# A change to a kernel

A Trainium2 kernel in Tile for eight cores. Each change is traced through the code before it is run; then its result is given, and at the end why.

## The inputs

From the reference program:

~~~python
D_MODEL = 1024
BATCH = 1
SEQ = 2048
DEPTH = 2
N_META = 16
BLOCK = 128
META_PAD = BLOCK - N_META
HEAD_DIM = 64
ROPE_THETA = 10000.0
NORM_EPS = 1e-6
NEG_INF = -1e30
SWA_HEADS = D_MODEL // (2 * HEAD_DIM)
SWA_KV_HEADS = SWA_HEADS // 4
SWA_GROUP = SWA_HEADS // SWA_KV_HEADS
SWA_WINDOW = 128
SWA_WIDTH = SWA_HEADS * HEAD_DIM
SWA_KV_WIDTH = SWA_KV_HEADS * HEAD_DIM
CONV_CHANNELS = D_MODEL // 2
CONV_WIDTH = 31
CONV_LN_EPS = 1e-5
SB_HEADS = D_MODEL // HEAD_DIM
SB_WIDTH = SB_HEADS * HEAD_DIM
AB_SPLITS = (SWA_WIDTH, SWA_KV_WIDTH, SWA_KV_WIDTH, SWA_WIDTH, 2 * CONV_CHANNELS, CONV_CHANNELS)
AB_IN = sum(AB_SPLITS)
AB_MIX = SWA_WIDTH + CONV_CHANNELS
SB_SPLITS = (SB_WIDTH, SB_WIDTH, SB_WIDTH, SB_WIDTH)
SB_IN = sum(SB_SPLITS)
N_EVEN = (DEPTH + 1) // 2
N_ODD = DEPTH // 2
kernel_name = "hybrid_swa_conformer_stickbreaking_trunk"
_drawn_inputs = setup_float32
def setup_float32(seed: int = 0) -> dict:
    key = jax.random.key(0)
    ks = jax.random.split(key, 16)
    f32 = jnp.float32
    nrm = lambda k, s: jax.random.normal(k, s, dtype=f32)
    return {
        "x": nrm(ks[0], (BATCH, SEQ, D_MODEL)),
        "meta_tokens": nrm(ks[1], (N_META, D_MODEL)),
        "ab_pre_norm": 1.0 + 0.05 * nrm(ks[2], (N_EVEN, D_MODEL)),
        "ab_w_in": nrm(ks[3], (N_EVEN, D_MODEL, AB_IN)) * D_MODEL ** -0.5,
        "ab_sinks": nrm(ks[4], (N_EVEN, SWA_HEADS)),
        "ab_conv_w": nrm(ks[5], (N_EVEN, CONV_WIDTH, CONV_CHANNELS)) * CONV_WIDTH ** -0.5,
        "ab_conv_b": 0.02 * nrm(ks[6], (N_EVEN, CONV_CHANNELS)),
        "ab_conv_ln_g": 1.0 + 0.05 * nrm(ks[7], (N_EVEN, CONV_CHANNELS)),
        "ab_conv_ln_b": 0.02 * nrm(ks[8], (N_EVEN, CONV_CHANNELS)),
        "ab_w_pw2": nrm(ks[9], (N_EVEN, CONV_CHANNELS, CONV_CHANNELS)) * CONV_CHANNELS ** -0.5,
        "ab_w_out": nrm(ks[10], (N_EVEN, AB_MIX, D_MODEL)) * AB_MIX ** -0.5,
        "ab_post_norm": 1.0 + 0.05 * nrm(ks[11], (N_EVEN, D_MODEL)),
        "sb_pre_norm": 1.0 + 0.05 * nrm(ks[12], (N_ODD, D_MODEL)),
        "sb_w_in": nrm(ks[13], (N_ODD, D_MODEL, SB_IN)) * D_MODEL ** -0.5,
        "sb_w_out": nrm(ks[14], (N_ODD, SB_WIDTH, D_MODEL)) * SB_WIDTH ** -0.5,
        "sb_post_norm": 1.0 + 0.05 * nrm(ks[15], (N_ODD, D_MODEL)),
    }
def setup_float32(seed=0):
    import zlib
    import numpy as np
    out = dict(_drawn_inputs(seed))
    spreads = {}
    factors = {'ab_sinks': 8.0, 'ab_conv_ln_b': 3.337}
    for name, (base, spread) in spreads.items():
        noise = np.random.default_rng([zlib.crc32(name.encode()), seed]).standard_normal(out[name].shape)
        drawn = base * np.exp(spread * noise) if base else spread * noise
        out[name] = __import__('jax').numpy.asarray(drawn.astype(out[name].dtype))
    for name, factor in factors.items():
        out[name] = (out[name] * factor).astype(out[name].dtype)
    return out
def setup_inputs():
    return {k: jnp.asarray(v).astype(jnp.bfloat16) for k, v in setup_float32(0).items()}
~~~

## The kernel

This version passes the check below. Parts that the changes do not touch are left out, as marked.

~~~python
from contextlib import ExitStack
import numpy as np
import ml_dtypes
import concourse.bass as bass
import concourse.tile as tile
from concourse import mybir
from concourse.kernels.custom_comms.mesh import tile_mesh_allgather_device
from concourse.libnrt import PhysicalAddress
from concourse.replica_groups import get_dma_mask_from_physical, logical_to_physical_core_id
F32 = mybir.dt.float32
BF = mybir.dt.bfloat16
I32 = mybir.dt.int32
ACT = mybir.ActivationFunctionType
ALU = mybir.AluOpType
AX = mybir.AxisListType
GROUPS = [list(range(8))]
NEG = -1e30
LEFT = 2.0 ** -36
def input_shard_spec():
    return {}
def _consts():
    bf = ml_dtypes.bfloat16
# ... lines 23 to 25 left out
    for r in range(8):
        pos = np.concatenate([16 + 256 * r - 128 + np.arange(384), np.arange(16)]).astype(np.float64)
        ang = inv[:, None] * pos[None, :]
        rope[r, :, 0] = np.tile(np.cos(ang), (4, 1))
        rope[r, :, 1] = np.tile(np.sin(ang), (4, 1))
# ... lines 31 to 64 left out
def _peer(arm, rank):
    phys = logical_to_physical_core_id(arm.logical - arm.logical % 8 + rank)
    return PhysicalAddress.from_phys(phys), get_dma_mask_from_physical(arm.pa.phys, phys)
def _engines_from(arm, rank):
    phys = logical_to_physical_core_id(arm.logical - arm.logical % 8 + rank)
    return bin(get_dma_mask_from_physical(phys, arm.pa.phys)).count("1")
def kernel(tc, ins, outs):
    nc = tc.nc
    out = outs[0]
    C = _consts()
# ... lines 75 to 77 left out
    POOL, SP = mybir.EngineType.Pool, mybir.EngineType.SP
    gath_in = nc.dram_tensor("gath_in", [2, 128, 1024], BF)
    gath = nc.dram_tensor("gath", [9, 2, 128, 1024], BF)
    cwdram = nc.dram_tensor("cwdram", [4, 8, 512], BF)
    ubd = [nc.dram_tensor("ubd%d" % j, [256, 336], BF) for j in range(2)]
    import contextlib
    with contextlib.ExitStack() as st:
        cpool = st.enter_context(tc.sbuf_pool(name="const", bufs=1))
        keep = st.enter_context(tc.sbuf_pool(name="keep", bufs=1))
        psA = st.enter_context(tc.psum_pool(name="psA", bufs=2))
        psB = st.enter_context(tc.psum_pool(name="psB", bufs=1))
        psT = st.enter_context(tc.psum_pool(name="psT", bufs=1))
        l0 = contextlib.ExitStack()
        xp = l0.enter_context(tc.sbuf_pool(name="xp", bufs=1))
        xin = xp.tile([128, 3, 1024], BF, name="xin")
        xm = xp.tile([16, 1024], BF, name="xm")
# ... lines 94 to 97 left out
        packa = cpool.tile([128, 304], BF, name="packa")
        nc.scalar.dma_start(out=packa[:], in_=cd["packa"][:, :])
        ident, rotT, cmask, mm = packa[:, 0:128], packa[:, 128:256], packa[:, 256:288], packa[0:16, 288:304]
        vecs = cpool.tile([28, 128], BF, name="vecs")
# ... lines 102 to 105 left out
        sink = cpool.tile([128, 8], BF, name="sink")
# ... lines 107 to 111 left out
        wq = win.tile([128, 8, 768], BF, name="wq")
        wglu = win.tile([128, 8, 1024], BF, name="wglu")
        wga = win.tile([128, 8, 512], BF, name="wga")
        wgb = win.tile([128, 8, 512], BF, name="wgb")
        packb = cpool.tile([128, 1474], BF, name="packb")
# ... lines 117 to 122 left out
        cwr = cpool.tile([128, 4, 32], BF, name="cwr")
        nc.sync.dma_start(out=wga[:], in_=w_in_d[:, :, 768:1280])
        nc.sync.dma_start(out=wgb[:], in_=w_in_d[:, :, 2304:2816])
        wpw = w0.tile([128, 4, 512], BF, name="wpw")
        wo0 = w0.tile([128, 8, 1024], BF, name="wo0")
        gpost = cpool.tile([128, 2, 1024], BF, name="gpost")
        w1d = ins["sb_w_in"][0].rearrange("(c p) n -> p c n", p=128)
        mhalf = cpool.tile([128, 4], F32, name="mhalf")
        nc.gpsimd.memset(mhalf[:], -0.5)
        onesb = cpool.tile([128, 128], BF, name="onesb")
        nc.vector.memset(onesb[:], 1.0)
        onesf = cpool.tile([128, 128], F32, name="onesf")
        identf = cpool.tile([128, 128], F32, name="identf")
        flag = cpool.tile([128, 2], F32, name="flag")
        kT1 = keep.tile([128, 3, 8, 128], BF, name="kT1")
        v1 = keep.tile([128, 3, 1024], BF, name="v1")
        mtu = keep.tile([128, 8, 16], BF, name="mtu")
        mt = keep.tile([128, 8, 128], BF, name="mt")
        vec = cpool.tile([128, 28], F32, name="vec")
        GAB, CB, LG, LB, GSB = 0, 8, 12, 16, 20
        def rstd_of(dst, ss, n, p=128):
            t = keep.tile([128, 4], F32, name="rs_tmp", tag="rs_tmp", bufs=4)
            nc.vector.tensor_scalar(t[:p, :n], ss, 1.0 / 1024, 1e-6, ALU.mult, ALU.add)
            nc.gpsimd.tensor_tensor(dst, t[:p, :n], mhalf[:p, :n], ALU.pow)
        a0 = l0.enter_context(tc.sbuf_pool(name="a0", bufs=1))
        hnT = a0.tile([128, 8, 400], BF, name="hnT")
        sq = a0.tile([128, 1024], BF, name="sq")
        ss0 = a0.tile([128, 4], F32, name="ss0")
        rs0 = a0.tile([128, 4], F32, name="rs0")
        nc.vector.memset(ss0[:], 1.0)
        def proj(ps, w, col, t0, t1, rhs=hnT):
            for c in range(8):
                nc.tensor.matmul(ps, w(c, col), rhs[:, c, t0:t1], start=(c == 0), stop=(c == 7))
        def w_lin(t):
            return lambda c, col: t[:, c, col:col + 128]
        qT = a0.tile([128, 4, 272], BF, name="qT")
        kT = a0.tile([128, 2, 400], BF, name="kT")
        def rope_out(dst, ps, t0, t1, n):
            qb = a0.tile([128, 400], BF, name="qb", tag="qb", bufs=2)
            nc.scalar.copy(qb[:, :n], ps)
            ps2 = psB.tile([128, 512], F32, name="ps2", tag="b")
            nc.tensor.matmul(ps2[:, :n], rotT, qb[:, :n], start=True, stop=True)
            t1_ = a0.tile([128, 400], BF, name="r1", tag="r1", bufs=2)
            t2_ = a0.tile([128, 400], BF, name="r2", tag="r2", bufs=2)
            nc.vector.tensor_tensor(t1_[:, :n], qb[:, :n], rope[:, 0, t0:t1], ALU.mult)
            nc.vector.tensor_tensor(t2_[:, :n], ps2[:, :n], rope[:, 1, t0:t1], ALU.mult)
            nc.vector.tensor_tensor(dst, t1_[:, :n], t2_[:, :n], ALU.add)
        ub = a0.tile([128, 4, 336], BF, name="ub")
        nc.vector.memset(ub[:, :, 286:316], 0.0)
        nc.vector.memset(ub[:, :, 332:336], 0.0)
        xs4 = a0.tile([128, 16, 330], BF, name="xs4")
        def f_q(i):
            ps = psA.tile([128, 512], F32, name="psq", tag="a")
            proj(ps[:, :272], w_lin(wq), 128 * i, 128, 400)
            rope_out(qT[:, i, :], ps[:, :272], 128, 400, 272)
        v0 = a0.tile([128, 4, 128], BF, name="v0")
        wkd = a0.tile([128, 8, 2, 2, 64], BF, name="wkd")
        xt = [(xin[:, 1, :], 128, 128), (xin[:, 2, :], 128, 256), (xm[:], 16, 384), (xin[:, 0, :], 128, 0)]
        ET = mybir.EngineType
        with tc.manual_schedule(engines={ET.PE, ET.DVE, ET.Pool, ET.Activation, ET.SP}):
            vps = psT.tile([128, 152], BF, name="vps", tag="t")
# ... lines 184 to 188 left out
            def x_out(i, tp):
                t, p, c0 = xt[i]
                nc.vector.tensor_tensor(hnT[:, 0:5, c0:c0 + p], tp[:, 0:5, :p], vec[:, GAB:GAB + 5].unsqueeze(2).to_broadcast([128, 5, p]), ALU.mult)
                for c in range(5, 8):
                    nc.scalar.activation(hnT[:, c, c0:c0 + p], tp[:, c, :p], ACT.Copy, scale=vec[:, GAB + c:GAB + c + 1])
            prev = None
            for i, (t, p, c0) in enumerate(xt):
                xn = a0.tile([128, 1024], BF, name="xn", tag="xn", bufs=2)
                nc.vector.tensor_scalar(xn[:p, :], t, rs0[:p, i:i + 1], None, ALU.mult)
                tp = psA.tile([128, 8, 128], BF, name="tp", tag="a")
# ... lines 199 to 203 left out
            x_out(3, prev)
            nc.gpsimd.tensor_copy(wkd[:, :, :, 0, :], wq[:, :, 512:640].rearrange("p c (k d) -> p c k d", k=2))
            nc.vector.tensor_copy(wkd[:, :, :, 1, :], wq[:, :, 512:640].rearrange("p c (k d) -> p c k d", k=2))
            f_q(0)
            for k in range(2):
                ps = psA.tile([128, 512], F32, name="psk", tag="a")
                proj(ps[:, :400], lambda c, kk: wkd[:, c, kk].rearrange("p a d -> p (a d)"), k, 0, 400)
                rope_out(kT[:, k, :], ps[:, :400], 0, 400, 400)
            ps = psA.tile([128, 512], F32, name="psv", tag="a")
            for t in range(4):
                p = 128 if t < 3 else 16
                for c in range(8):
                    nc.tensor.matmul(ps[:p, 128 * t:128 * t + 128], hnT[:, c, 128 * t:128 * t + p], wq[:, c, 640:768], start=(c == 0), stop=(c == 7))
            nc.scalar.copy(v0[:, 0:3, :], ps[:, 0:384].rearrange("p (t d) -> p t d", t=3))
            nc.scalar.copy(v0[:16, 3, :], ps[:16, 384:512])
            for o, (k, n) in list(zip(vo, vl))[1:]:
                nc.scalar.dma_start(out=vecs[o:o + n, :], in_=ins[k][0, :].rearrange("(c p) -> c p", p=128))
# ... lines 221 to 226 left out
            for j, k in enumerate(("ab_post_norm", "sb_post_norm")):
                nc.sync.dma_start(out=gpost[:, j, :], in_=ins[k][0, :].partition_broadcast(128))
            nc.gpsimd.memset(onesf[:], 1.0)
            nc.gpsimd.memset(kT1[:, 0], 0.0)
            nc.gpsimd.memset(v1[:, 0], 0.0)
            nc.gpsimd.memset(mt[:], 0.0)
            nc.gpsimd.tensor_copy(identf[:], ident)
            nc.gpsimd.tensor_copy(flag[:], packb[:, 1344:1346])
        def f_vec():
            vps = psT.tile([128, 152], BF, name="vps", tag="t")
            nc.tensor.transpose(vps[:, 0:28], vecs[:], ident[0:28, 0:28])
            nc.vector.tensor_copy(vec[:, 8:28], vps[:, 8:28])
        def f_glu(i):
            psb = psA.tile([128, 512], F32, name="psgb", tag="a")
            proj(psb[:, :302], w_lin(wglu), 512 + 128 * i, 98, 400)
            tb = a0.tile([128, 302], BF, name="tb", tag="tb", bufs=2)
            nc.scalar.activation(tb[:], psb[:, :302], ACT.Tanh, scale=0.5)
            psa = psA.tile([128, 512], F32, name="psga", tag="a")
# ... lines 245 to 255 left out
        ga = a0.tile([128, 4, 272], BF, name="ga")
        gb = a0.tile([128, 4, 272], BF, name="gb")
        def f_gate(w, g, i):
            ps = psA.tile([128, 512], F32, name="psg", tag="a")
            proj(ps[:, :272], w_lin(w), 128 * i, 128, 400)
            tg = a0.tile([128, 272], BF, name="tg", tag="tg", bufs=2)
            nc.scalar.activation(tg[:], ps[:, :272], ACT.Tanh, scale=0.5)
            nc.vector.scalar_tensor_tensor(g[:, i, :], tg[:], 1.0, ps[:, :272], ALU.add, ALU.mult)
        mixT = a0.tile([128, 8, 272], BF, name="mixT")
        nsink = cpool.tile([128, 8], F32, name="nsink")
        nc.vector.tensor_scalar(nsink[:], sink[:], -1.0, None, ALU.mult)
        state = {}
        def at_a(i, qb):
# ... lines 269 to 272 left out
            sc = psB.tile([128, 2, 512], F32, name="sc", tag="b2", bufs=2)
            for h in range(2):
                r = slice(64 * h, 64 * h + 64)
                nc.tensor.matmul(sc[:np_, h, 0:16], qT[r, i, q0:q0 + np_], kT[r, kv, 384:400], start=True, stop=(qb < 2), skip_group_check=True)
                if qb < 2:
                    nc.tensor.matmul(sc[:, h, 16:272], qT[r, i, q0:q0 + 128], kT[r, kv, q0:q0 + 256], start=True, stop=False, skip_group_check=True)
            for h in range(2):
                if qb < 2:
                    nc.tensor.matmul(sc[:, h, 16:272], ident, m0[:, qb, 16:272], start=False, stop=True, skip_group_check=True)
                else:
                    nc.tensor.matmul(sc[:16, h, 0:16], ident[0:16, 0:16], mm, start=False, stop=True, skip_group_check=True)
            nm = a0.tile([128, 2], F32, name="nm", tag="nm", bufs=3)
            nc.vector.tensor_reduce(nm[:np_], sc[:np_, :, 0:nk], AX.X, ALU.max, negate=True)
            m_ = a0.tile([128, 2], F32, name="m_", tag="m_", bufs=3)
            ns = nsink[:np_, 2 * i:2 * i + 2]
            nc.vector.scalar_tensor_tensor(m_[:np_], nm[:np_], 0.125, ns, ALU.mult, ALU.min)
            p_ = a0.tile([128, 2, 272], BF, name="p_", tag="p_", bufs=3)
            rsum = a0.tile([128, 4], F32, name="rsum", tag="rsum", bufs=3)
            dsk = a0.tile([128, 2], F32, name="dsk", tag="dsk", bufs=3)
# ... lines 292 to 296 left out
            rd = a0.tile([128, 2], F32, name="rd", tag="rd", bufs=3)
# ... lines 298 to 301 left out
        def at_b(i, qb):
            p_ = state[i, qb]
            np_ = 128 if qb < 2 else 16
            tp = psT.tile([128, 2, 3, 128], BF, name="tpp", tag="t")
            pT = a0.tile([128, 2, 3, 128], BF, name="pT", tag="pT", bufs=2)
            for h in range(2):
                nc.tensor.transpose(tp[:16, h, 0, :np_], p_[:np_, h, 0:16], ident[:np_, :np_])
                if qb < 2:
                    nc.tensor.transpose(tp[:, h, 1, :], p_[:, h, 16:144], ident)
                    nc.tensor.transpose(tp[:, h, 2, :], p_[:, h, 144:272], ident)
            nc.scalar.copy(pT[:16, :, 0, :np_], tp[:16, :, 0, :np_])
            if qb < 2:
                nc.vector.tensor_copy(pT[:, :, 1:3, :], tp[:, :, 1:3, :])
            state[i, qb] = pT
        def at_c(i, qb):
            pT = state.pop((i, qb))
            vr = slice(64 * (i // 2), 64 * (i // 2) + 64)
            np_ = 128 if qb < 2 else 16
            q0 = 128 * qb
            o = psB.tile([128, 512], F32, name="o0", tag="b")
            for h in range(2):
                r = slice(64 * h, 64 * h + 64)
                nc.tensor.matmul(o[r, 0:np_], v0[0:16, 3, vr], pT[:16, h, 0, :np_], start=True, stop=(qb == 2))
                if qb < 2:
                    nc.tensor.matmul(o[r, 0:128], v0[:, qb, vr], pT[:, h, 1, :], start=False, stop=False)
                    nc.tensor.matmul(o[r, 0:128], v0[:, qb + 1, vr], pT[:, h, 2, :], start=False, stop=True)
            nc.vector.scalar_tensor_tensor(mixT[:, i, q0:q0 + np_], o[:, 0:np_], 0.5, ga[:, i, q0:q0 + np_], ALU.mult, ALU.mult)
        yb = a0.tile([128, 4, 272], BF, name="yb")
        cws = a0.tile([128, 8, 16], F32, name="cws")
        cwd = a0.tile([128, 16, 8, 32], BF, name="cwd")
        def f_cw():
            tpw = psT.tile([128, 128], BF, name="tpw", tag="t")
            nc.tensor.transpose(tpw[:], cwr[:].rearrange("p s c -> p (s c)"), ident)
            nc.scalar.copy(cws[:].rearrange("p q g -> p (q g)"), tpw[:])
            nc.gpsimd.memset(cws[96:128, 7, :], 0.0)
        def f_cwd(i):
            nc.gpsimd.tensor_tensor(
                cwd[:, 4 * i:4 * i + 4],
                cmask.unsqueeze(1).unsqueeze(1).to_broadcast([128, 4, 8, 32]),
                cws[:].rearrange("p q g -> p g q")[:, 4 * i:4 * i + 4].unsqueeze(3).to_broadcast([128, 4, 8, 32]), ALU.mult)
        def f_conv(i):
            ps = psA.tile([128, 512], F32, name="psc", tag="a")
            for q in range(8):
                for g in range(4):
                    nc.tensor.matmul(ps[32 * g:32 * g + 32, :302], cwd[:, 4 * i + g, q, :], xs4[:, 4 * i + g, 4 * q:4 * q + 302], start=(q == 0), stop=(q == 7), skip_group_check=True, tile_position=(0, 32 * g))
            nc.scalar.activation(yb[:, i, 0:256], ps[:, 0:256], ACT.Identity, bias=vec[:, CB + i:CB + i + 1])
            nc.scalar.activation(yb[:, i, 256:272], ps[:, 286:302], ACT.Identity, bias=vec[:, CB + i:CB + i + 1])
        mean = a0.tile([128, 272], BF, name="mean")
        xc = a0.tile([128, 4, 272], BF, name="xc")
        sqc = a0.tile([128, 4, 272], BF, name="sqc")
        c2 = a0.tile([128, 4, 272], BF, name="c2")
        def f_ln1():
            mps = psA.tile([128, 512], F32, name="mps", tag="a")
            for i in range(4):
                nc.tensor.matmul(mps[:, :272], onesb[:], yb[:, i, :], start=(i == 0), stop=(i == 3))
            nc.scalar.activation(mean[:], mps[:, :272], ACT.Copy, scale=1.0 / 512)
            nc.vector.tensor_tensor(xc[:], yb[:], mean[:].unsqueeze(1).to_broadcast([128, 4, 272]), ALU.subtract)
            nc.vector.tensor_tensor(sqc[:], xc[:], xc[:], ALU.mult)
        def f_ln2():
            vps2 = psB.tile([128, 512], F32, name="vps2", tag="b")
# ... lines 362 to 365 left out
            var = a0.tile([128, 4], F32, name="var")
            nc.gpsimd.memset(var[:], 1.0)
            nc.vector.tensor_scalar(var[:, 0:2], vps2[:, 0:2], 1.0 / 512, 1e-5, ALU.mult, ALU.add)
            nc.vector.tensor_scalar(var[:16, 2:3], vps2[:16, 2:3], 1.0 / 512, 1e-5, ALU.mult, ALU.add)
            rv = a0.tile([128, 4], F32, name="rv")
            nc.gpsimd.tensor_tensor(rv[:, 0:3], var[:, 0:3], mhalf[:, 0:3], ALU.pow)
            rb = psA.tile([128, 512], F32, name="rb", tag="a")
            for t in range(3):
                p = 128 if t < 2 else 16
                dg = a0.tile([128, 128], F32, name="dg", tag="dg", bufs=2)
                nc.vector.tensor_scalar(dg[:p, :p], identf[:p, :p], rv[:p, t:t + 1], None, ALU.mult)
                nc.tensor.matmul(rb[:, 128 * t:128 * t + p], onesf[:p, :], dg[:p, :p], start=True, stop=True)
            state["rb"] = rb
        def f_ln3():
            rb = state["rb"]
            nc.vector.tensor_tensor(xc[:], xc[:], rb[:, 0:272].unsqueeze(1).to_broadcast([128, 4, 272]), ALU.mult)
            for i in range(4):
                nc.vector.tensor_scalar(xc[:, i, :], xc[:, i, :], vec[:, LG + i:LG + i + 1], vec[:, LB + i:LB + i + 1], ALU.mult, ALU.add)
            for i in range(2):
                nc.scalar.activation(sqc[:, 2 * i:2 * i + 2], xc[:, 2 * i:2 * i + 2], ACT.Tanh, scale=0.5)
                nc.vector.scalar_tensor_tensor(c2[:, 2 * i:2 * i + 2], sqc[:, 2 * i:2 * i + 2], 1.0, xc[:, 2 * i:2 * i + 2], ALU.add, ALU.mult)
        def f_ln4():
            for j in range(4):
                ps = psA.tile([128, 512], F32, name="psp", tag="a")
                for i in range(4):
                    nc.tensor.matmul(ps[:, :272], wpw[:, i, 128 * j:128 * j + 128], c2[:, i, :], start=(i == 0), stop=(i == 3))
                nc.vector.scalar_tensor_tensor(mixT[:, 4 + j, :], ps[:, :272], 0.25, gb[:, j, :], ALU.mult, ALU.mult)
        ys = {}
        def wout0(t, cs):
            p = 128 if t < 2 else 16
            if t not in ys:
                ys[t] = psB.tile([128, 2, 512], F32, name="y", tag="b2", bufs=2)
            for n in range(2):
                for c in cs:
                    nc.tensor.matmul(ys[t][:p, n, :], mixT[:, c, 128 * t:128 * t + p], wo0[:, c, 512 * n:512 * n + 512], start=(c == 0), stop=(c == 7), skip_group_check=True)
        units = [(i, qb) for i in range(4) for qb in (0, 1, 2)]
        F = lambda f, *a: (lambda: f(*a))
# ... lines 403 to 427 left out
        wl1 = st.enter_context(tc.sbuf_pool(name="wl1", bufs=1, side="right", reuse_waits="tile"))
        w1 = [wl1.tile([128, 8, 1024], BF, name="w1_%d" % j) for j in range(3)]
        for j in (1, 0, 2):
            nc.sync.dma_start(out=w1[j][:], in_=w1d[:, :, 1024 * j:1024 * (j + 1)])
        wout0(1, range(4))
        f_ln4()
        wout0(0, range(4))
        h1 = keep.tile([128, 2, 1024], F32, name="h1")
        h1nT = keep.tile([128, 8, 256], BF, name="h1nT")
        st1 = keep.tile([128, 16], F32, name="st1")
        hds = {}
        def n_a(t):
            p = 128 if t < 2 else 16
            y = ys[t][:p].rearrange("p a b -> p (a b)")
            sqt = a0.tile([128, 1024], BF, name="sqt", tag="sqt", bufs=2)
            nc.scalar.activation(sqt[:p], y, ACT.Square, accum_out=st1[:p, 4 * t:4 * t + 1])
            rstd_of(st1[:p, 4 * t + 1:4 * t + 2], st1[:p, 4 * t:4 * t + 1], 1, p)
        def n_b(t):
            p = 128 if t < 2 else 16
            y = ys[t][:p].rearrange("p a b -> p (a b)")
            yg = a0.tile([128, 1024], F32, name="yg", tag="yg", bufs=2)
            if t == 2:
                hds[2] = a0.tile([16, 1024], F32, name="hm")
            hd, xs = (h1[:, t, :], xin[:, 1 + t, :]) if t < 2 else (hds[2][:], xm[:])
            hds[t] = hd
            sqt = a0.tile([128, 1024], BF, name="sqt", tag="sqt", bufs=2)
            s2 = a0.tile([128, 2], F32, name="s2", tag="s2", bufs=2)
            for n in range(2):
                cs = slice(512 * n, 512 * n + 512)
                nc.vector.scalar_tensor_tensor(yg[:p, cs], y[:, cs], st1[:p, 4 * t + 1:4 * t + 2], gpost[:p, 0, cs], ALU.mult, ALU.mult)
                nc.vector.tensor_tensor(hd[:, cs], yg[:p, cs], xs[:, cs], ALU.add)
                nc.scalar.activation(sqt[:p, cs], hd[:, cs], ACT.Square, accum_out=s2[:p, n:n + 1])
            nc.vector.tensor_tensor(st1[:p, 4 * t + 2:4 * t + 3], s2[:p, 0:1], s2[:p, 1:2], ALU.add)
            rstd_of(st1[:p, 4 * t + 3:4 * t + 4], st1[:p, 4 * t + 2:4 * t + 3], 1, p)
        def n_c(t):
            p = 128 if t < 2 else 16
            hn = a0.tile([128, 1024], BF, name="hn", tag="hn", bufs=2)
            rs = st1[:p, 4 * t + 3:4 * t + 4]
            nc.scalar.activation(hn[:p, 0:512], hds[t][:, 0:512], ACT.Copy, scale=rs)
            nc.vector.tensor_scalar(hn[:p, 512:1024], hds[t][:, 512:1024], rs, None, ALU.mult)
            tp = psT.tile([128, 8, 128], BF, name="tp1", tag="t")
            for c in range(8):
                nc.tensor.transpose(tp[:, c, :p], hn[:p, 128 * c:128 * c + 128], ident[:p, :p])
            k = 3 if t < 2 else 0
            dst = h1nT[:, :, 128 * t:128 * t + 128] if t < 2 else mtu[:]
            nc.vector.tensor_tensor(dst[:, k:8], tp[:, k:8, :p], vec[:, GSB + k:GSB + 8].unsqueeze(2).to_broadcast([128, 8 - k, p]), ALU.mult)
            for c in range(k):
                nc.scalar.activation(dst[:, c], tp[:, c, :], ACT.Copy, scale=vec[:, GSB + c:GSB + c + 1])
        wout0(1, range(4, 8))
        n_a(1)
        wout0(0, range(4, 8))
        n_a(0)
        n_b(1)
        n_b(0)
        n_c(1)
        n_c(0)
        wout0(2, range(8))
        n_a(2)
        n_b(2)
        n_c(2)
        nc.vector.tensor_scalar(mt[:, :, 112:128], mtu[:], flag[:, 1:2], None, ALU.mult)
        l0.close()
        wl3 = st.enter_context(tc.sbuf_pool(name="wl3", bufs=1))
        wg1 = wl3.tile([128, 8, 1024], BF, name="wg1")
        nc.sync.dma_start(out=wg1[:], in_=w1d[:, :, 3072:4096])
        wo1 = wl3.tile([128, 8, 1024], BF, name="wo1")
        nc.sync.dma_start(out=wo1[:], in_=ins["sb_w_out"][0].rearrange("(c p) n -> p c n", p=128))
        a1 = st.enter_context(tc.sbuf_pool(name="a1", bufs=1))
        qT1 = a1.tile([128, 8, 256], BF, name="qT1")
        gT1 = a1.tile([128, 8, 256], BF, name="gT1")
        one_c = a1.tile([128, 4, 257], BF, name="one_c")
        nc.gpsimd.memset(one_c[:], 0.0)
        nc.gpsimd.memset(one_c[:, :, 256:257], 1.0)
        wts = []
        for b in range(3):
            wt = a1.tile([128, 4, 257], F32, name="wt%d" % b)
            nc.gpsimd.memset(wt[:, :, 256:257], 0.0)
            wts.append(wt)
        def kown(i, t):
            ps = psA.tile([128, 512], F32, name="psk1", tag="a")
            proj(ps[:, :128], w_lin(w1[1]), 128 * i, 128 * t, 128 * t + 128, h1nT)
            nc.scalar.copy(kT1[:, 1 + t, i, :], ps[:, :128])
        def qown(i):
            ps = psA.tile([128, 512], F32, name="psq1", tag="a")
            proj(ps[:, :256], w_lin(w1[0]), 128 * i, 0, 256, h1nT)
            nc.scalar.copy(qT1[:, i, :], ps[:, :256])
        def vown(t, ns=(0, 1)):
            for n in ns:
                ps = psA.tile([128, 512], F32, name="psv1", tag="a")
                for c in range(8):
                    nc.tensor.matmul(ps[:], h1nT[:, c, 128 * t:128 * t + 128], w1[2][:, c, 512 * n:512 * n + 512], start=(c == 0), stop=(c == 7))
                nc.scalar.copy(v1[:, 1 + t, 512 * n:512 * n + 512], ps[:])
        def gproj(i):
            ps = psA.tile([128, 512], F32, name="psg1", tag="a")
            proj(ps[:, :256], w_lin(wg1), 128 * i, 0, 256, h1nT)
            sg = a1.tile([128, 256], BF, name="sg", tag="sg", bufs=2)
            nc.scalar.activation(sg[:], ps[:, :256], ACT.Sigmoid)
            nc.vector.tensor_tensor(gT1[:, i, :], sg[:], ps[:, :256], ALU.mult)
        def kmeta():
            ps = psA.tile([128, 512], F32, name="pskm", tag="a")
            for i in range(8):
                proj(ps[:, 16 * i:16 * i + 16], w_lin(w1[1]), 128 * i, 112, 128, mt)
            kx = kT1[:, 0, :, 112:128]
            nc.vector.tensor_tensor(kx, kx, ps[:, 0:128].rearrange("p (i t) -> p i t", i=8), ALU.add)
        def vmeta():
            ps = psA.tile([128, 512], F32, name="psvm", tag="a")
            for i in range(8):
                proj(ps[:, 16 * i:16 * i + 16], w_lin(w1[2]), 128 * i, 112, 128, mt)
            nc.scalar.copy(vt[:, :, 112:128], ps[:, 0:128].rearrange("p (i t) -> p i t", i=8))
            tp = psT.tile([128, 8, 128], BF, name="tpv", tag="t")
            for i in range(8):
                nc.tensor.transpose(tp[:, i, :], vt[:, i, :], ident)
            nc.vector.tensor_tensor(v1[:, 0], v1[:, 0], tp[:].rearrange("p i t -> p (i t)"), ALU.add)
        pl = a1.tile([128, 2, 16], F32, name="pl")
        avs = {}
        cnt = [0]
        dummy = a1.tile([1, 1], F32, name="dummy")
        fl = a1.tile([128, 4], F32, name="fl")
        fli = a1.tile([1, 2], I32, name="fli")
        def older_flag():
            nc.vector.tensor_reduce(fl[:, 0:2], pl[:], AX.X, ALU.max)
            nc.vector.scalar_tensor_tensor(fl[:, 2:3], fl[:, 0:1], flag[:, 0:1], fl[:, 1:2], ALU.mult, ALU.max)
            nc.vector.tensor_scalar(fl[:, 3:4], fl[:, 2:3], LEFT, None, ALU.is_gt)
            fp = psT.tile([1, 1], F32, name="fp", tag="t")
            nc.tensor.matmul(fp[:], onesf[:, 0:1], fl[:, 3:4], start=True, stop=True)
            nc.vector.tensor_copy(fli[:, 0:1], fp[:])
            return nc.values_load(fli[0:1, 0:1], min_val=0, max_val=128)
        def older_keys(qb, some):
            qs = slice(128 * qb, 128 * qb + 128)
            D = lambda a, n: bass.ds(a, n)
            def keys(K, V, nk, bias):
                n1 = nk + 1
                with tc.For_i(0, 4, 1) as g:
                    z = psB.tile([128, 4, 256], F32, name="zf", tag="b2", bufs=2)
                    qk = a1.tile([128, 2, 2, 128], BF, name="qk", tag="qk")
                    nc.vector.tensor_copy(qk[:, 0], qT1[:, D(2 * g, 2), qs])
                    nc.vector.tensor_copy(qk[:, 1, :, :nk], K[:, D(2 * g, 2), :])
                    for hh in range(4):
                        r = slice(64 * (hh // 2), 64 * (hh // 2) + 64)
                        nc.tensor.matmul(z[:, hh, :nk], qk[r, 0, hh % 2, :], qk[r, 1, hh % 2, :nk], start=True, stop=True, skip_group_check=True)
                    w = a1.tile([128, 4 * 257], F32, name="wf", tag="P", bufs=2)[:, 0:4 * n1]
                    P = a1.tile([128, 4 * 257], F32, name="Pf", tag="P", bufs=2)[:, 0:4 * n1]
                    d = a1.tile([128, 1024], F32, name="df", tag="yg1", bufs=1)[:, 0:4 * n1]
                    w4, P4, d4 = (t.rearrange("p (a t) -> p a t", a=4) for t in (w, P, d))
                    nc.vector.memset(w, 0.0)
                    nc.scalar.activation(w4[:, :, 0:nk], z[:, :, 0:nk], ACT.Sigmoid, scale=-0.125, bias=bias)
                    nc.vector.memset(d, 0.0)
                    left = pl[:, qb, D(4 * g, 4)]
                    nc.vector.tensor_copy(d4[:, :, nk], left)
                    nc.vector.tensor_tensor_scan(P[:, ::-1], w[:, ::-1], d[:, ::-1], 1.0, ALU.mult, ALU.add)
                    nc.vector.tensor_copy(left, P4[:, :, 0])
                    a_ = a1.tile([128, 4, 128], BF, name="af", tag="af", bufs=1)
                    nc.vector.tensor_tensor(a_[:, :, 0:nk], P4[:, :, 1:n1], P4[:, :, 0:nk], ALU.subtract)
                    tp = psT.tile([128, 4, 128], BF, name="tpf", tag="t")
                    for hh in range(4):
                        nc.tensor.transpose(tp[:nk, hh, :], a_[:, hh, 0:nk], ident)
                    aT = a1.tile([128, 4, 128], BF, name="aTf", tag="aTf", bufs=1)
                    nc.scalar.copy(aT[:nk], tp[:nk])
                    vg = a1.tile([128, 256], BF, name="vg", tag="vg")
                    nc.vector.tensor_copy(vg[:nk], V[:nk, D(256 * g, 256)])
                    o = psB.tile([128, 2, 128], F32, name="of", tag="b")
                    for ii in range(2):
                        for hh in range(2):
                            nc.tensor.matmul(o[64 * hh:64 * hh + 64, ii, :], vg[:nk, 128 * ii + 64 * hh:128 * ii + 64 * hh + 64], aT[:nk, 2 * hh + ii, :], start=True, stop=True, skip_group_check=True)
                    t_ = a1.tile([128, 2, 128], F32, name="tf", tag="tf")
                    nc.vector.tensor_tensor(t_[:], o[:], gT1[:, D(2 * g, 2), qs], ALU.mult)
                    m = mix1[:, D(2 * g, 2), qs]
                    nc.vector.tensor_tensor(m, m, t_[:], ALU.add)
            def kv(h, nk):
                K = a1.tile([128, 8, 128], BF, name="Kf", tag="sqt1", bufs=1)
                V = a1.tile([128, 1024], BF, name="Vf", tag="Vf", bufs=1)
                with tc.For_i(0, 8, 1) as i:
                    ps = psA.tile([128, 512], F32, name="pskf", tag="a")
                    for c in range(8):
                        nc.tensor.matmul(ps[:, :nk], w1[1][:, c, D(128 * i, 128)], h[:, c, :], start=(c == 0), stop=(c == 7))
                    nc.scalar.copy(K[:, D(i, 1), :nk].rearrange("p a t -> p (a t)"), ps[:, :nk])
                    ps = psA.tile([128, 512], F32, name="psvf", tag="a")
                    for c in range(8):
                        nc.tensor.matmul(ps[:nk, 0:128], h[:, c, :], w1[2][:, c, D(128 * i, 128)], start=(c == 0), stop=(c == 7))
                    nc.scalar.copy(V[:nk, D(128 * i, 128)], ps[:nk, 0:128])
                return K[:, :, :nk], V
            with tc.If(some > 0), tc.For_i(0, 17, 1) as j:
                t = (32 - j) % 17
                fb = a1.tile([128, 2], F32, name="fb", tag="fb")
                nc.sync.dma_start(out=fb[:], in_=cd["fbias"][bass.ds(pid * 17 + t, 1)].rearrange("o p u -> (o p) u"))
                h = a1.tile([128, 8, 128], BF, name="hf", tag="vt")
                nc.sync.dma_start(out=h[:].rearrange("p c t -> p (c t)"), in_=gath[:, :, :, :].rearrange("r u p f -> (r u) p f")[bass.ds(t, 1)].rearrange("o p f -> (o p) f"))
                K, V = kv(h, 128)
                keys(K, V, 128, fb[:, qb:qb + 1])
        og1 = w1[0]
        og0 = a1.tile([128, 2, 8, 512], BF, name="og0")
        def sb_a(g, qb):
            z = psB.tile([128, 4, 256], F32, name="z", tag="b2", bufs=2)
            for hh in range(4):
                i, r = 2 * g + hh % 2, slice(64 * (hh // 2), 64 * (hh // 2) + 64)
                nc.tensor.matmul(z[:, hh, :], qT1[r, i, 128 * qb:128 * qb + 128], kT1[r, qb:qb + 2, i, :], start=True, stop=(qb == 1), skip_group_check=True)
                if qb == 0:
                    nc.tensor.matmul(z[:, hh, 0:128], onesb[r, :], pad[r, :], start=False, stop=True, skip_group_check=True)
            w = wts[cnt[0] % 3]
            cnt[0] += 1
            nc.scalar.activation(w[:, :, 0:256], z[:], ACT.Sigmoid, scale=-0.125)
            nc.gpsimd.affine_select(out=w[:, :, 128:256], in_=w[:, :, 128:256], pattern=[[0, 4], [-1, 128]], compare_op=ALU.is_gt, fill=1.0, base=0, channel_multiplier=1)
            P = a1.tile([128, 4, 257], F32, name="P", tag="P", bufs=2)
            flat = lambda t: t[:].rearrange("p a t -> p (a t)")[:, ::-1]
            nc.vector.tensor_tensor_scan(flat(P), flat(w), flat(one_c), 1.0, ALU.mult, ALU.add)
            a_ = a1.tile([128, 4, 256], BF, name="a_", tag="a_", bufs=3)
            nc.vector.tensor_tensor(a_[:], P[:, :, 1:257], P[:, :, 0:256], ALU.subtract)
            nc.vector.tensor_copy(pl[:, qb, 4 * g:4 * g + 4], P[:, :, 0])
            avs[g, qb] = a_
        def sb_b(g, qb):
            a_ = avs[g, qb]
            tp = psT.tile([128, 4, 2, 128], BF, name="tpa", tag="t")
            for hh in range(4):
                for b in range(2):
                    nc.tensor.transpose(tp[:, hh, b, :], a_[:, hh, 128 * b:128 * b + 128], ident)
            aT = a1.tile([128, 4, 2, 128], BF, name="aT", tag="aT", bufs=4)
            nc.scalar.copy(aT[:], tp[:])
            avs[g, qb] = aT
        mix1 = a1.tile([128, 8, 256], BF, name="mix1")
        def sb_c(g, qb):
            aT = avs.pop((g, qb))
            o = psB.tile([128, 2, 128], F32, name="o1", tag="b")
            for ii in range(2):
                i = 2 * g + ii
                for hh in range(2):
                    r = slice(64 * hh, 64 * hh + 64)
                    for b in range(2):
                        nc.tensor.matmul(o[r, ii, :], v1[:, qb + b, 128 * i + 64 * hh:128 * i + 64 * hh + 64], aT[:, 2 * hh + ii, b, :], start=(b == 0), stop=(b == 1), skip_group_check=True)
            nc.vector.tensor_tensor(mix1[:, 2 * g:2 * g + 2, 128 * qb:128 * qb + 128], o[:], gT1[:, 2 * g:2 * g + 2, 128 * qb:128 * qb + 128], ALU.mult)
        vt = a1.tile([128, 8, 128], BF, name="vt", tag="vt")
        nc.vector.memset(vt[:], 0.0)
        mtp = a1.tile([128, 8, 128], BF, name="mtp", tag="ot", bufs=2)
        nc.vector.memset(mtp[:], 0.0)
        nc.vector.tensor_copy(mtp[:, :, 112:128], mtu[:])
        nc.sync.dma_start(out=gath[8, 0], in_=mtp[:].rearrange("p c t -> p (c t)"))
        pool_order = ExitStack()
        pool_order.enter_context(tc.manual_schedule(engines={POOL, mybir.EngineType.DVE}))
        with tc.collective(replica_groups=GROUPS, shared_outs=[kT1[:, 0], v1[:, 0]], sems=2, alternate_barrier_sems=True) as cc:
            def send_halo(sem, dst, src):
                for arm in tc.SwitchCoreId([POOL], n=128):
                    r = arm.logical % 8
                    if r < 7:
                        pa, mask = _peer(arm, r + 1)
                        cc.remote_dma(dst, src, remote_sem=sem, pid=pa.pnc, routing_id=pa.rid, dma_engine_mask=mask)
                    else:
                        cc.wait_entry_barrier(synchronizes=[dst])
                    if r > 0:
                        cc.wait_inc(sem, _engines_from(arm, r - 1), acquire=[dst])
            for i in range(8):
                kown(i, 1)
            send_halo(cc.sems[0], kT1[:, 0].rearrange("p i t -> p (i t)"), kT1[:, 2].rearrange("p i t -> p (i t)"))
            for i in range(8):
                qown(i)
                kown(i, 0)
                if i == 0:
                    nc.scalar.activation(dummy[:], qT1[0:1, 0, 0:1], ACT.Sigmoid)
                if i % 2:
                    sb_a(i // 2, 1)
            kmeta()
            sb_a(0, 0)
            vown(1)
            send_halo(cc.sems[1], v1[:, 0], v1[:, 2])
        for t in range(2):
            nc.sync.dma_start(out=gath_in[t].rearrange("p (c t) -> p c t", c=8), in_=h1nT[:, :, 128 * t:128 * t + 128])
        tile_mesh_allgather_device(tc, gath[0:8], gath_in[:, :, :], replica_groups=GROUPS)
        sb_b(0, 1)
        sb_a(1, 0)
        vown(0, (0,))
        sb_b(1, 1)
        vown(0, (1,))
        sb_a(2, 0)
        sb_b(2, 1)
        ys1 = {}
        def wout1(t, n, cs=range(8)):
            if t not in ys1:
                ys1[t] = psB.tile([128, 2, 512], F32, name="y1", tag="b2", bufs=2)
            for c in cs:
                nc.tensor.matmul(ys1[t][:, n, :], mix1[:, c, 128 * t:128 * t + 128], wo1[:, c, 512 * n:512 * n + 512], start=(c == 0), stop=(c == 7), skip_group_check=True)
        def post1(t):
            y = ys1[t]
            sqt = a1.tile([128, 1024], BF, name="sqt1", tag="sqt1", bufs=1)
            ssf = a1.tile([128, 4], F32, name="ssf", tag="ssf", bufs=2)
            yf = y[:].rearrange("p a b -> p (a b)")
            for n in range(2):
                cs = slice(512 * n, 512 * n + 512)
                nc.scalar.activation(sqt[:, cs], yf[:, cs], ACT.Square, accum_out=ssf[:, 2 + n:3 + n])
            nc.vector.tensor_tensor(ssf[:, 0:1], ssf[:, 2:3], ssf[:, 3:4], ALU.add)
            rstd_of(ssf[:, 1:2], ssf[:, 0:1], 1)
            yg = a1.tile([128, 1024], F32, name="yg1", tag="yg1", bufs=1)
            ot = a1.tile([128, 1024], BF, name="ot", tag="ot", bufs=2)
            for n in range(2):
                cs = slice(512 * n, 512 * n + 512)
                nc.vector.scalar_tensor_tensor(yg[:, cs], yf[:, cs], ssf[:, 1:2], gpost[:, 1, cs], ALU.mult, ALU.mult)
                nc.vector.tensor_tensor(ot[:, cs], yg[:, cs], h1[:, t, cs], ALU.add)
                if t == 0 or n == 1:
                    collect(t, ot, slice(512 * n * (1 - t), 512 * n + 512), n * (1 - t))
        gproj(0)
        sb_b(3, 1)
        gproj(1)
        sb_a(3, 0)
        sb_c(0, 1)
        gproj(2)
        sb_b(0, 0)
        gproj(3)
        sb_c(1, 1)
        with tc.collective(replica_groups=GROUPS, shared_outs=[og0[:], og1[:]], sems=3) as cc:
            def collect(t, ot, cs, piece):
                land = (og0[:, piece], og1[:])[t]
                slot = (lambda r: og0[:, piece, r, :], lambda r: og1[:, r, :])[t]
                sem = cc.sems[2 * t + piece]
                for arm in tc.SwitchCoreId([POOL, SP], n=128):
                    r = arm.logical % 8
                    if r:
                        pa, mask = _peer(arm, 0)
                        cc.remote_dma(slot(r), ot[:, cs], remote_sem=sem, pid=pa.pnc, routing_id=pa.rid, dma_engine_mask=mask)
                    else:
                        cc.wait_entry_barrier(synchronizes=[land])
                        cc.wait_inc(sem, sum(_engines_from(arm, s) for s in range(1, 8)), acquire=[land])
                        dst = out[0].rearrange("(r t p) d -> t p r d", t=2, p=128)[t, :, :, cs]
                        nc.sync.dma_start(out=dst[:, 0, :], in_=ot[:, cs])
                        nc.sync.dma_start(out=dst[:, 1:8, :], in_=land[:, 1:8, :])
            gproj(4)
            sb_b(1, 0)
            gproj(5)
            sb_c(2, 1)
            vmeta()
            sb_b(2, 0)
            gproj(6)
            some = older_flag()
            gproj(7)
            sb_c(3, 1)
            sb_b(3, 0)
            pool_order.close()
            older_keys(1, some)
            wout1(1, 0)
            sb_c(0, 0)
            wout1(1, 1)
            sb_c(1, 0)
            sb_c(2, 0)
            sb_c(3, 0)
            older_keys(0, some)
            post1(1)
            wout1(0, 0)
            wout1(0, 1)
            post1(0)
~~~

## The check

Each version is built for the chip and then run in the instruction-level simulator with its race detector on. The run must end, and the outputs must be finite and agree with the reference within bounds. A version can fail by a data race, a semaphore race, a deadlock, NaN or inf, wrong values, a read of memory that it has not written, or a refusal by the build. The simulator fills memory that was never written with NaN and refuses most reads of bytes that still belong to an earlier tile. Tile gives a tile its slot at its first write; tiles of one tag take their slots in the order in which the code first writes them, while other ready work may be reordered; a deadlock over slots is found when the kernel is built.

## Change 1, to the kernel above

~~~diff
--- before.py
+++ after.py
@@ -522,7 +522,9 @@
             proj(ps[:, :256], w_lin(wg1), 128 * i, 0, 256, h1nT)
             sg = a1.tile([128, 256], BF, name="sg", tag="sg", bufs=2)
             nc.scalar.activation(sg[:], ps[:, :256], ACT.Sigmoid)
-            nc.vector.tensor_tensor(gT1[:, i, :], sg[:], ps[:, :256], ALU.mult)
+            gx = a1.tile([128, 256], F32, name="gx", tag="gx", bufs=2)
+            nc.scalar.copy(gx[:], ps[:, :256])
+            nc.gpsimd.tensor_tensor(gT1[:, i, :], sg[:], gx[:], ALU.mult)
         def kmeta():
             ps = psA.tile([128, 512], F32, name="pskm", tag="a")
             for i in range(8):
@@ -644,17 +646,18 @@
             nc.scalar.copy(aT[:], tp[:])
             avs[g, qb] = aT
         mix1 = a1.tile([128, 8, 256], BF, name="mix1")
-        def sb_c(g, qb):
-            aT = avs.pop((g, qb))
-            o = psB.tile([128, 2, 128], F32, name="o1", tag="b")
-            for ii in range(2):
-                i = 2 * g + ii
-                for hh in range(2):
-                    r = slice(64 * hh, 64 * hh + 64)
-                    for b in range(2):
-                        nc.tensor.matmul(o[r, ii, :], v1[:, qb + b, 128 * i + 64 * hh:128 * i + 64 * hh + 64], aT[:, 2 * hh + ii, b, :], start=(b == 0), stop=(b == 1), skip_group_check=True)
-            nc.vector.tensor_tensor(mix1[:, 2 * g:2 * g + 2, 128 * qb:128 * qb + 128], o[:], gT1[:, 2 * g:2 * g + 2, 128 * qb:128 * qb + 128], ALU.mult)
-        vt = a1.tile([128, 8, 128], BF, name="vt", tag="vt")
+        def sb_c(u, qb):
+            o = psB.tile([128, 4, 128], F32, name="o1", tag="b")
+            for g in (2 * u, 2 * u + 1):
+                aT = avs.pop((g, qb))
+                for ii in range(2):
+                    i = 2 * g + ii
+                    for hh in range(2):
+                        r = slice(64 * hh, 64 * hh + 64)
+                        for b in range(2):
+                            nc.tensor.matmul(o[r, i % 4, :], v1[:, qb + b, 128 * i + 64 * hh:128 * i + 64 * hh + 64], aT[:, 2 * hh + ii, b, :], start=(b == 0), stop=(b == 1), skip_group_check=True)
+            nc.vector.tensor_tensor(mix1[:, 4 * u:4 * u + 4, 128 * qb:128 * qb + 128], o[:], gT1[:, 4 * u:4 * u + 4, 128 * qb:128 * qb + 128], ALU.mult)
+        vt = a1.tile([128, 8, 128], BF, name="vt", tag="vtm")
         nc.vector.memset(vt[:], 0.0)
         mtp = a1.tile([128, 8, 128], BF, name="mtp", tag="ot", bufs=2)
         nc.vector.memset(mtp[:], 0.0)
@@ -681,9 +684,10 @@
                 kown(i, 0)
                 if i == 0:
                     nc.scalar.activation(dummy[:], qT1[0:1, 0, 0:1], ACT.Sigmoid)
+                if i == 5:
+                    kmeta()
                 if i % 2:
                     sb_a(i // 2, 1)
-            kmeta()
             sb_a(0, 0)
             vown(1)
             send_halo(cc.sems[1], v1[:, 0], v1[:, 2])
@@ -725,11 +729,15 @@
         sb_b(3, 1)
         gproj(1)
         sb_a(3, 0)
+        sb_b(0, 0)
+        for i in range(2, 6):
+            gproj(i)
         sb_c(0, 1)
-        gproj(2)
-        sb_b(0, 0)
-        gproj(3)
+        gproj(6)
+        gproj(7)
         sb_c(1, 1)
+        sb_b(1, 0)
+        some = older_flag()
         with tc.collective(replica_groups=GROUPS, shared_outs=[og0[:], og1[:]], sems=3) as cc:
             def collect(t, ot, cs, piece):
                 land = (og0[:, piece], og1[:])[t]
@@ -746,27 +754,17 @@
                         dst = out[0].rearrange("(r t p) d -> t p r d", t=2, p=128)[t, :, :, cs]
                         nc.sync.dma_start(out=dst[:, 0, :], in_=ot[:, cs])
                         nc.sync.dma_start(out=dst[:, 1:8, :], in_=land[:, 1:8, :])
-            gproj(4)
-            sb_b(1, 0)
-            gproj(5)
-            sb_c(2, 1)
-            vmeta()
-            sb_b(2, 0)
-            gproj(6)
-            some = older_flag()
-            gproj(7)
-            sb_c(3, 1)
-            sb_b(3, 0)
             pool_order.close()
             older_keys(1, some)
             wout1(1, 0)
+            vmeta()
+            wout1(1, 1)
+            post1(1)
+            sb_b(2, 0)
             sb_c(0, 0)
-            wout1(1, 1)
+            sb_b(3, 0)
             sb_c(1, 0)
-            sb_c(2, 0)
-            sb_c(3, 0)
             older_keys(0, some)
-            post1(1)
             wout1(0, 0)
             wout1(0, 1)
             post1(0)
~~~

### Trace

1. The diff by hunk.
 - `gproj`: a new tile `gx` (F32, tag "gx", bufs=2) is filled by `nc.scalar.copy`, and the product moves from DVE to Pool.
 - `sb_c(u, qb)`: handles two g values, with `o` now [128,4,128] F32 in tag "b".
 - `vt`: tag "vt" becomes "vtm".
 - `kmeta()`: moves to i == 5, ahead of `sb_a(2, 1)`.
 - Before the second collective: `sb_b(0,0)`, all `gproj`, both `sb_c(.,1)`, `sb_b(1,0)` and `older_flag`.
 - Inside it: `vmeta` and `post1(1)` now stand between the two `older_keys` calls, with `sb_b(2,0)` and `sb_b(3,0)`.

2. `gproj` operands. Pool cannot reach PSUM; `nc.gpsimd.tensor_tensor(gT1[:, i, :], sg[:], gx[:], ALU.mult)` names three SBUF tiles. `gx` is written in full (256 columns) by ACT, which may read PSUM. A bf16 times F32 product into bf16 on Pool already occurs in `f_cwd` (`cmask` with `cws`). Each Pool core works on its own partitions on both sides, and the inputs come from ACT, so the dependencies are cross-engine ones that Tile tracks.

3. SBUF space, with free bytes rounded to 32.
 - const: 608+256+32+2976+256+4096+32+256+512+512+32+128+32 = 9728.
 - keep: 6144+6144+256+2048+8192+4096+64+128 = 27072.
 - wl1 is 49152 and wl3 is 32768.
 - a1, named tiles: qT1 and gT1 8192, one_c 2080, wts 12384, pl and small ones 224, og0 16384, mix1 4096.
 - a1, tags: sg 1024, gx 2048, qk 1024, P 8256, yg1 4096, af+aTf 2048, vg 512, tf 1024, sqt1 2048, Vf 2048, fb 32, vt 2048, vtm 2048, a_ 6144, aT 8192, ot 4096, ssf 64. Together a1 is 90112.
 - The total is 208832, against about 208 KiB, so about 4,000 bytes remain. The omitted lines before `wq` open `win` and `w0`; their weights serve layer 0 only, and whether they close with `l0` is not printed. The printed sum fits.

4. PSUM. `o` is 4·128·4 = 2048 bytes, exactly one bank. Banks: psA 2, psB 1 + 2·2, psT 1, in all 8. Does a start flag on one group spoil another? The Trainium skill's PSUM page says `first_mm` clears bits over the whole bank and written quadrants, but not data. In `sb_c` each group is b=0 (start) then b=1 (accumulate) with nothing between, and PE completes matmuls in order. For u=0, i=0..3 use columns 0..3; for u=1, i=4..7 give i % 4 = 0..3. Finished columns keep their data, and the final multiply reads all four on both 64-row halves.

5. Operands of `sb_c`. `sb_c(0,1)` takes aT (0,1),(1,1), v1[:,1] and v1[:,2], and gT1 0..3; `gproj(0..5)` precede it. `sb_c(1,1)` takes aT (2,1),(3,1) and gT1 4..7, after `gproj(7)`. mix1 for qb=1 is complete before `older_keys(1, some)` adds to it. For qb=0, both calls precede `older_keys(0, some)`.

6. Tag "aT" has 4 slots: (0,1),(1,1),(2,1),(3,1) fill them, and `sb_b(0,0)` asks for a fifth before `sb_c(0,1)` stands in the code. Is that a cycle? The waiting write is `nc.scalar.copy(aT[:], tp[:])` on ACT; `pool_order` fixes only POOL and DVE. The slot is freed by the matmuls of `sb_c(0,1)`, which need aT (0,1),(1,1), v1 and the tag "b" bank, and not psT or aT(0,0). PE and ACT may run that other ready work, so the slot comes free. `sb_c(0,1)` releases two slots, enough for (0,0) and (1,0); `sb_c(1,1)` frees two more for (2,0),(3,0).

7. Tag "a_" has 3 slots and its writer is DVE in fixed order. The eighth tile, (3,0), needs the first five released, hence the transposes of `sb_b(0,0)`. Those need psT, held by tpa(3,1) until its copy into the fourth aT slot, which is free. They need no later DVE instruction: (0,0) was subtracted earlier in DVE order. The fourth tile, (3,1), likewise needs `sb_b(0,1)` on freely ordered PE. No loop appears.

8. Pool order around `gproj`: products 0 and 1, the affine_select of (3,0), then products 2..7. The affine_select needs wts[7 % 3 = 1], last read by scan (0,0), cnt 4, earlier on DVE. sg and gx have two slots each, freed in Pool order; DVE's `sb_c(0,1)` multiply waits for products 0..3 and none of them waits for it. That closes the Pool/DVE pair.

9. `kmeta` at i == 5. All `kown(i, 1)` and the kT1 halo come first; the DVE add follows the Pool wait that acquires `kT1[:, 0]`. As data, the sending rank needs only its kT1[:,2]. One psA slot may be held meanwhile, leaving the other. `sb_a(g,1)` reads kT1 blocks 1 and 2; after `kmeta` itself, block 0 is first read by `sb_a(0, 0)`, still later.

10. `older_flag` reads the whole `pl`: all eight `sb_a` stand before it, and `fl[:, 3:4]` and `fp` are unchanged. `fp` takes psT after tpa(1,0), whose copy has a slot by step 6. No psT tile stays live into the If.

11. `vmeta` after `older_keys(1)`. `hf` uses tag "vt"; a live `vt` in that one slot would have blocked it, and "vtm" separates them. `nc.vector.memset(vt[:], 0.0)` still covers columns 0..111. v1[:,0] is updated before `sb_c(0, 0)` reads it; `older_keys` uses V built from w1[2], not v1.

12. `post1(1)` before `older_keys(0)`. Tags run in code order: yg1 as df, yg1(1), df, yg1(0); sqt1 as Kf, sqt1, Kf, sqt1; ot as mtp, ot(1), ot(0). Does the landing buffer overwrite live weights? `og1 = w1[0]`, while `kv` reads w1[1] and w1[2]; `qown` was the last reader of w1[0]. Rank 0 may stall for seven peers, but their sends do not depend on its later loop. Sem 2 (t=1, piece 0) is distinct from sems 0 and 1 used by t=0.

13. The second collective opens after more work, still under the Pool manual order, so its barrier stays behind the halo and gather collectives. `some` is loaded before both Ifs. y1(1) is released ahead of the second loop's `zf`, easing tag "b2".

14. Weighing: no certain fault was found. The riskiest new access is the fifth aT write ahead of its releaser, closed by `pool_order.enter_context(tc.manual_schedule(engines={POOL, mybir.EngineType.DVE}))`, which leaves ACT and PE free. Residual risks are the margin of about 4,000 bytes and the collective step between two dynamic loops. The forecast is that the version passes.

Verdict before the run: it passes the check (chance of passing: 77 in 100).

### Result

The version passed the check.

## Why change 1 passed

A near version deadlocked:

~~~text
concourse.bass_interp.DeadlockException: Deadlock detected!
Tile hf_2731 (needed by I-2716, BassTileConditionalBlock from kernel.py::611) is waiting for a slot of tag 'vt' of pool 'a1' (bufs=1); all of that tag's slots are held by vt_1501.
If the tiles on a line above must be live at the same time, raise bufs= for their tag or give some of them another tag.
Core 0, ins I-2816, InstMatmult from kernel.py::709 deadlocked waiting for instruction I-2814, InstTensorTensor from kernel.py::597 to complete in instruction I-2816
Core 0, ins I-2816, InstMatmult from kernel.py::709 deadlocked waiting for instruction I-2783, InstMatmult from kernel.py::569 to start in instruction I-2816
[cut]
~~~

From that version to this one:

~~~diff
--- before.py
+++ after.py
@@ -658,5 +658,5 @@
                             nc.tensor.matmul(o[r, i % 4, :], v1[:, qb + b, 128 * i + 64 * hh:128 * i + 64 * hh + 64], aT[:, 2 * hh + ii, b, :], start=(b == 0), stop=(b == 1), skip_group_check=True)
             nc.vector.tensor_tensor(mix1[:, 4 * u:4 * u + 4, 128 * qb:128 * qb + 128], o[:], gT1[:, 4 * u:4 * u + 4, 128 * qb:128 * qb + 128], ALU.mult)
-        vt = a1.tile([128, 8, 128], BF, name="vt", tag="vt")
+        vt = a1.tile([128, 8, 128], BF, name="vt", tag="vtm")
         nc.vector.memset(vt[:], 0.0)
         mtp = a1.tile([128, 8, 128], BF, name="mtp", tag="ot", bufs=2)
~~~

The dangerous place is the move of `vmeta()` from before `older_keys(1, some)` to after it. `vt` is first written by `nc.vector.memset(vt[:], 0.0)`, long before the loop, and last read by `nc.tensor.transpose(tp[:, i, :], vt[:, i, :], ident)` in `vmeta`. Inside `older_keys`, `h = a1.tile([128, 8, 128], BF, name="hf", tag="vt")` takes its slot from tag "vt", which has one.

With both tiles on that tag, `hf` needs a slot that only `vmeta` frees. The message says this: the tile `hf_2731`, needed by a `BassTileConditionalBlock`, waits for tag 'vt' (bufs=1), "held by vt_1501". The printed message lines do not name what chains `vmeta` behind the block, but the order of first writes in one tag does: `psvm` in `vmeta` and `pskf` in the block both use psA's tag "a", and the code writes `pskf` first. So `vmeta` cannot run ahead of the block to free `vt`. The single differing line, `tag="vtm"`, gives `vt` its own 2048-byte slot, so `hf` never waits for it.

The earlier passing kernel shared the tag safely because `vmeta()` stood before `older_keys(1, some)`. The deciding rule, that a slot returns only after its tile's last access, comes from the message and the code. The deadlock was found by the tool in the near version. No chip run is shown.

The trace in hindsight. Step 11 decided it: "a live `vt` in that one slot would have blocked it, and "vtm" separates them". The near run confirms exactly that.

Step 9 is false where it says "the DVE add follows the Pool wait that acquires `kT1[:, 0]`". By default `cc.wait_inc` executes nothing on Pool; the add itself waits for the count because it touches `kT1[:, 0]`. Its conclusion stands.

Step 14 ranked the fifth aT write as riskiest, while the shown deadlock lay in the slot of step 11. The recount of step 3 agrees: 208832 bytes, about 4,000 free, for the printed tiles; closure of `win` and `w0` rests on left-out lines. Step 13's barrier placement was partly assumed. The pass settles the space and slot-order doubts for the build and simulator.

To carry over. When a tile's last reader is moved past a loop or `tc.If` block, list the tags used inside the block and check that none has its only slot still held by that tile.
